# Residual add in the paired output projection of the mixer, and the statistics schedule at the start of the second feed-forward block

A Trainium2 kernel in Tile, reviewed for correctness before it was run.

## The reference

~~~python
import math
import jax, jax.numpy as jnp
from jax import lax
import numpy as np
D_MODEL = 1024
BATCH = 1
SEQ = 512
DEPTH = 1
CHUNK = 64
EPS = 1e-6
HG_HEADS = 8
HG_DK = 128
HG_DV = D_MODEL // HG_HEADS
HG_WIDTH_K = HG_HEADS * HG_DK
HG_WIDTH_V = HG_HEADS * HG_DV
GDN_QK_HEADS = 8
GDN_V_HEADS = 16
GDN_DK = 128
GDN_DV = 128
GDN_WIDTH_K = GDN_QK_HEADS * GDN_DK
GDN_WIDTH_V = GDN_V_HEADS * GDN_DV
CONV_K = 4
D_FF = 2816
IN_SIZES = (HG_WIDTH_K, HG_WIDTH_K, HG_WIDTH_V, HG_WIDTH_V,
            GDN_WIDTH_K, GDN_WIDTH_K, GDN_WIDTH_V, GDN_V_HEADS, GDN_V_HEADS, GDN_WIDTH_V,
            D_MODEL, D_MODEL)
IN_WIDTH = sum(IN_SIZES)
kernel_name = "hgrn2_gdn_gated_macaron_block"
def rmsnorm(x, g):
    xf = x.astype(jnp.float32)
    y = xf * lax.rsqrt(jnp.mean(xf * xf, axis=-1, keepdims=True) + EPS)
    return (y * g).astype(x.dtype)
def l2norm(x):
    return x * lax.rsqrt(jnp.sum(x * x, axis=-1, keepdims=True) + EPS)
def swiglu(x, w_in, w_out):
    a, b = jnp.split(x @ w_in, 2, axis=-1)
    return (jax.nn.silu(a) * b) @ w_out
def to_chunks(t, n_heads):
    B, S = t.shape[:2]
    t = t.reshape(B, S // CHUNK, CHUNK, n_heads, -1)
    return jnp.transpose(t, (0, 3, 1, 2, 4))
def from_chunks(t):
    B, H, NC, C, d = t.shape
    return jnp.transpose(t, (0, 2, 3, 1, 4)).reshape(B, NC * C, H, d)
def causal_short_conv(x, w):
    K = w.shape[0]
    S = x.shape[1]
    xp = jnp.pad(x, ((0, 0), (K - 1, 0), (0, 0)))
    return sum(xp[:, j:j + S] * w[j] for j in range(K))
def hgrn2_chunked(q, k, v, log_f):
    B, H, NC, C, DK = q.shape
    DV = v.shape[-1]
    b_cum = jnp.cumsum(log_f, axis=3)
    causal = jnp.tril(jnp.ones((C, C), dtype=bool))[:, :, None]
    def step(S, inp):
        q_c, k_c, v_c, b_c = inp
        inter = jnp.einsum('bhtk,bhkv->bhtv', q_c * jnp.exp(b_c), S)
        diff = b_c[:, :, :, None, :] - b_c[:, :, None, :, :]
        decay = jnp.exp(jnp.where(causal, diff, -jnp.inf))
        scores = jnp.einsum('bhtk,bhsk,bhtsk->bhts', q_c, k_c, decay)
        intra = jnp.einsum('bhts,bhsv->bhtv', scores, v_c)
        b_end = b_c[:, :, -1, :]
        k_to_end = k_c * jnp.exp(b_end[:, :, None, :] - b_c)
        S = jnp.exp(b_end)[..., None] * S + jnp.einsum('bhsk,bhsv->bhkv', k_to_end, v_c)
        return S, inter + intra
    S0 = jnp.zeros((B, H, DK, DV), jnp.float32)
    xs = (jnp.moveaxis(q, 2, 0), jnp.moveaxis(k, 2, 0), jnp.moveaxis(v, 2, 0), jnp.moveaxis(b_cum, 2, 0))
    _, o = lax.scan(step, S0, xs)
    return jnp.moveaxis(o, 0, 2)
def gated_delta_chunked(q, k, v, beta, g):
    B, H, NC, C, DK = q.shape
    DV = v.shape[-1]
    gam = jnp.cumsum(g, axis=-1)
    incl = jnp.tril(jnp.ones((C, C), dtype=bool))
    strict = jnp.tril(jnp.ones((C, C), dtype=bool), -1)
    diff = gam[..., :, None] - gam[..., None, :]
    Lmat = jnp.exp(jnp.where(incl, diff, -jnp.inf))
    kb = k * beta[..., None]
    A = jnp.where(strict, jnp.einsum('bhntk,bhnsk->bhnts', kb, k) * Lmat, 0.0)
    eye = jnp.eye(C, dtype=A.dtype)
    T = lax.linalg.triangular_solve(eye + A, jnp.broadcast_to(eye, A.shape),
                                    left_side=True, lower=True, unit_diagonal=True)
    u = jnp.matmul(T, v * beta[..., None])
    w = jnp.matmul(T, kb * jnp.exp(gam)[..., None])
    qk = jnp.einsum('bhntk,bhnsk->bhnts', q, k) * Lmat
    def step(S, inp):
        q_c, k_c, u_c, w_c, qk_c, gam_c = inp
        v_new = u_c - jnp.einsum('bhtk,bhkv->bhtv', w_c, S)
        o = (jnp.einsum('bhtk,bhkv->bhtv', q_c * jnp.exp(gam_c)[..., None], S)
             + jnp.einsum('bhts,bhsv->bhtv', qk_c, v_new))
        g_end = gam_c[..., -1]
        k_to_end = k_c * jnp.exp(g_end[..., None] - gam_c)[..., None]
        S = S * jnp.exp(g_end)[..., None, None] + jnp.einsum('bhsk,bhsv->bhkv', k_to_end, v_new)
        return S, o
    S0 = jnp.zeros((B, H, DK, DV), jnp.float32)
    xs = tuple(jnp.moveaxis(t, 2, 0) for t in (q, k, u, w, qk, gam))
    _, o = lax.scan(step, S0, xs)
    return jnp.moveaxis(o, 0, 2)
def hybrid_mixer(u, w_in, lb, hgrn_out_norm, conv_w, a_log, dt_bias, gdn_out_norm,
                 w_branch_hgrn, w_branch_gdn, w_out):
    B, S, _ = u.shape
    f32 = jnp.float32
    proj = (u @ w_in).astype(f32)
    offsets = np.cumsum(IN_SIZES)[:-1].tolist()
    (hq, hf, hi, hg, gq, gk, gv, ga, gb, gz, gate_h, gate_g) = jnp.split(proj, offsets, axis=-1)
    lb = lb.astype(f32)
    log_f = jnp.logaddexp(jnp.log(lb), jnp.log1p(-lb) + jax.nn.log_sigmoid(hf))
    k_h = -jnp.expm1(log_f)
    q_h = jax.nn.silu(hq) * HG_DK ** -0.5
    o_h = hgrn2_chunked(to_chunks(q_h, HG_HEADS), to_chunks(k_h, HG_HEADS),
                        to_chunks(hi, HG_HEADS), to_chunks(log_f, HG_HEADS))
    o_h = rmsnorm(from_chunks(o_h), hgrn_out_norm) * jax.nn.silu(hg).reshape(B, S, HG_HEADS, HG_DV)
    y_h = o_h.reshape(B, S, HG_WIDTH_V) @ w_branch_hgrn
    qkv = jax.nn.silu(causal_short_conv(jnp.concatenate([gq, gk, gv], axis=-1), conv_w))
    cq, ck, cv = jnp.split(qkv, [GDN_WIDTH_K, 2 * GDN_WIDTH_K], axis=-1)
    rep = GDN_V_HEADS // GDN_QK_HEADS
    q_g = l2norm(cq.reshape(B, S, GDN_QK_HEADS, GDN_DK)) * GDN_DK ** -0.5
    k_g = l2norm(ck.reshape(B, S, GDN_QK_HEADS, GDN_DK))
    q_g = jnp.repeat(q_g, rep, axis=2).reshape(B, S, GDN_V_HEADS * GDN_DK)
    k_g = jnp.repeat(k_g, rep, axis=2).reshape(B, S, GDN_V_HEADS * GDN_DK)
    beta = jax.nn.sigmoid(gb)
    g = -jnp.exp(a_log.astype(f32)) * jax.nn.softplus(ga + dt_bias)
    o_g = gated_delta_chunked(to_chunks(q_g, GDN_V_HEADS), to_chunks(k_g, GDN_V_HEADS),
                              to_chunks(cv, GDN_V_HEADS),
                              to_chunks(beta[..., None], GDN_V_HEADS)[..., 0],
                              to_chunks(g[..., None], GDN_V_HEADS)[..., 0])
    o_g = rmsnorm(from_chunks(o_g), gdn_out_norm) * jax.nn.silu(gz).reshape(B, S, GDN_V_HEADS, GDN_DV)
    y_g = o_g.reshape(B, S, GDN_WIDTH_V) @ w_branch_gdn
    y = jax.nn.sigmoid(gate_h) * y_h + jax.nn.sigmoid(gate_g) * y_g
    return (y @ w_out).astype(u.dtype)
def setup_inputs(seed: int = 0) -> dict:
    key = jax.random.key(seed)
    ks = jax.random.split(key, 20)
    f32 = jnp.float32
    L = DEPTH
    def dense(k, shape):
        return jax.random.normal(k, shape, f32) * shape[-2] ** -0.5
    def gain(k, shape):
        return 1.0 + 0.05 * jax.random.normal(k, shape, f32)
    A = jax.random.uniform(ks[8], (L, GDN_V_HEADS), f32, 1.0, 16.0)
    dt = jnp.exp(jax.random.uniform(ks[9], (L, GDN_V_HEADS), f32, math.log(1e-3), math.log(1e-1)))
    dt_bias = dt + jnp.log(-jnp.expm1(-dt))
    return {
        "x": jax.random.normal(ks[0], (BATCH, SEQ, D_MODEL), f32),
        "ffn1_norm": gain(ks[1], (L, D_MODEL)),
        "ffn1_w_in": dense(ks[2], (L, D_MODEL, 2 * D_FF)),
        "ffn1_w_out": dense(ks[3], (L, D_FF, D_MODEL)),
        "mix_norm": gain(ks[4], (L, D_MODEL)),
        "w_in": dense(ks[5], (L, D_MODEL, IN_WIDTH)),
        "hgrn_lb_logits": 0.5 * jax.random.normal(ks[6], (L + 1, HG_WIDTH_K), f32),
        "hgrn_out_norm": gain(ks[7], (L, HG_DV)),
        "gdn_conv_w": 0.5 * jax.random.normal(ks[10], (L, CONV_K, 2 * GDN_WIDTH_K + GDN_WIDTH_V), f32),
        "gdn_a_log": jnp.log(A),
        "gdn_dt_bias": dt_bias,
        "gdn_out_norm": gain(ks[11], (L, GDN_DV)),
        "w_branch_hgrn": dense(ks[12], (L, HG_WIDTH_V, D_MODEL)),
        "w_branch_gdn": dense(ks[13], (L, GDN_WIDTH_V, D_MODEL)),
        "w_out": dense(ks[14], (L, D_MODEL, D_MODEL)),
        "ffn2_norm": gain(ks[15], (L, D_MODEL)),
        "ffn2_w_in": dense(ks[16], (L, D_MODEL, 2 * D_FF)),
        "ffn2_w_out": dense(ks[17], (L, D_FF, D_MODEL)),
        "final_norm": gain(ks[18], (D_MODEL,)),
    }
def reference(x, ffn1_norm, ffn1_w_in, ffn1_w_out, mix_norm, w_in, hgrn_lb_logits,
              hgrn_out_norm, gdn_conv_w, gdn_a_log, gdn_dt_bias, gdn_out_norm,
              w_branch_hgrn, w_branch_gdn, w_out, ffn2_norm, ffn2_w_in, ffn2_w_out,
              final_norm):
    lb_all = jnp.cumsum(jax.nn.softmax(hgrn_lb_logits.astype(jnp.float32), axis=0), axis=0)
    h = x
    for l in range(DEPTH):
        h = h + 0.5 * swiglu(rmsnorm(h, ffn1_norm[l]), ffn1_w_in[l], ffn1_w_out[l])
        h = h + hybrid_mixer(rmsnorm(h, mix_norm[l]), w_in[l], lb_all[l], hgrn_out_norm[l],
                             gdn_conv_w[l], gdn_a_log[l], gdn_dt_bias[l], gdn_out_norm[l],
                             w_branch_hgrn[l], w_branch_gdn[l], w_out[l])
        h = h + 0.5 * swiglu(rmsnorm(h, ffn2_norm[l]), ffn2_w_in[l], ffn2_w_out[l])
    return rmsnorm(h, final_norm)
_drawn_inputs = setup_inputs
def setup_inputs(seed=0):
    import zlib
    import numpy as np
    out = dict(_drawn_inputs(seed))
    spreads = {}
    factors = {'hgrn_lb_logits': 3.155, 'hgrn_out_norm': 3.602, 'gdn_out_norm': 3.592, 'ffn2_norm': 3.122}
    for name, (base, spread) in spreads.items():
        noise = np.random.default_rng([zlib.crc32(name.encode()), seed]).standard_normal(out[name].shape)
        drawn = base * np.exp(spread * noise) if base else spread * noise
        out[name] = __import__('jax').numpy.asarray(drawn.astype(out[name].dtype))
    for name, factor in factors.items():
        out[name] = (out[name] * factor).astype(out[name].dtype)
    return out
~~~

## The kernel before

This version passed the check below.

Parts that the change does not touch are left out, as marked.

~~~python
from contextlib import ExitStack, nullcontext
import numpy as np
import concourse.bass as bass
import concourse.tile as tile
from concourse import mybir
F32 = mybir.dt.float32
F32R = mybir.dt.float32r
I32 = mybir.dt.int32
AF = mybir.ActivationFunctionType
ALU = mybir.AluOpType
PSUM = bass.MemoryType.PSUM
DRAM = bass.MemoryType.DRAM
P = 128
T = 512
NT = T // P
D = 1024
KD = D // P
FF = 2816
KF = FF // P
EPS = 1e-6
HH = 8
QH = 8
VH = 16
C_F1, C_MX, C_F2, C_FN, C_HN, C_GN, C_LB, C_CV = 0, 8, 16, 24, 32, 33, 34, 50
C_N = C_CV + 32 * 4
LEVELS = (1, 2, 4, 8, 16)
DENSE = (
# ... lines 28 to 31 left out
MERGE = (None, None, "a", "a", "b", "b", None, None)
WB = 6
RW, SW, COMB, LEAD = 8, 4, 8, 9
FOLD1 = (0, 0, 0, 0, 1), (0, 0, 1)
ORDER = [*range(4, 19), 20, 21, 0, 1, 2, 3, 19]
FLAT = [*range(6), *range(17, 22), 6, 7, 8], [*range(17, 22), *range(9)]
EXTRA = ((1, 3, 5, 7), (1, 3, 5, 7), (1, 3, 5, 7), (5, 7))
TA = 6
RB = 3
KEEP = 2
STAY = (15,)
CONVS = 7
SLACK = 0.8
OUT = 0, 1, (2, 3), (4, 5), 6, 7
TAIL = 3
TURN = 22
FRESH = 5
LAG = dict(raw=3.5, gb=6.5, nb=6, m=7, out=5.5, back=6, turn=5.5)
EASE = 2.5
TURNED = (0, 1)
SHIFT = 19
DEPTH = 3, 4
AGE = 3
LANES = {"a": 2, "b": 2, "d": 1, "e": 1}
WAIT = 4
# ... lines 57 to 121 left out
def body(tc, xT, cst, sqc, hmask, dta, w1o, w1a, w2a, wt, wn, wab, wbh, wbg, wo, w1b, w2b, gfin, y, dbg=None):
    nc = tc.nc
    pe, act, dve, pool, sp = nc.tensor, nc.scalar, nc.vector, nc.gpsimd, nc.sync
    ctx = ExitStack()
    cp = ctx.enter_context(tc.tile_pool(name="cp", bufs=1))
    wp = ctx.enter_context(tc.tile_pool(name="wp", bufs=1))
    psd = ctx.enter_context(tc.tile_pool(name="psd", bufs=2, space=PSUM))
    psc = ctx.enter_context(tc.tile_pool(name="psc", bufs=1, space=PSUM))
    dr = ctx.enter_context(tc.tile_pool(name="dr", bufs=1, space=DRAM))
    cp.tile([P, 96], F32, name="edge")
    h = cp.tile([P, KD, T], F32, name="h")
    uh = cp.tile([P, KD, T], F32R, name="uh")
    ul = cp.tile([P, KD, T], F32R, name="ul")
    acc = cp.tile([P, T], F32, name="acc")
    rbc = cp.tile([P, T], F32, name="rbc")
    cs = cp.tile([P, 256], F32, name="cs")
    sq = cp.tile([P, 3, P], F32, name="sq")
    ident, tri, strict = sq[:, 0], sq[:, 1], sq[:, 2]
    hm = cp.tile([P, 5, 64], F32, name="hm")
    dtab = cp.tile([P, 32], F32, name="dtab")[:16, :2]
    ones = cp.tile([P, P], F32, name="ones")
    dve.memset(ones, 1.0)
    mhalf = cp.tile([P, 16], F32, name="mhalf")
    dve.memset(mhalf, -0.5)
    rcols = cp.tile([P, 16], F32, name="rcol")
# ... lines 147 to 150 left out
    def pair(lane=None, off=0):
        taken[0] += 1
        n = "wv"[taken[0] % 2 if lane is None else lane]
        return halves(wp.tile([P, 1088], F32R, tag=n, name="wp", bufs=WB // 2), off)
    def slab(src):
        f = src.shape[-1]
        lo, hi = pair()
        raw = wp.tile([P, 512], F32, tag="raw", name="raw", bufs=RB)
# ... lines 159 to 167 left out
    def dense(src, nk, xs, m=P, n=T, lane=None):
        if lane is None:
            pt = psd.tile([P, T], F32, tag="mm", name="pmm")
        else:
            pt = psc.tile([P, T], F32, tag="p" + lane, name="pmm", bufs=LANES[lane])
# ... lines 173 to 189 left out
    def sqacc(kt, pl, tag="sw", bufs=SW, add=pool, place=None):
        if kt == 0:
            act.activation(acc, h[:, kt], AF.Square)
            return None
        s = pl.tile([P, T], F32, tag=tag, name="sqt", bufs=bufs) if place is None else place
        act.activation(s, h[:, kt], AF.Square)
        if kt < KD - 1:
            add.tensor_tensor(acc, acc, s, op=ALU.add)
        return s
    def stats(pl, *parts):
        def sums():
            pt = psc.tile([P, T], F32, tag="pd", name="pst")
# ... lines 202 to 205 left out
        def spread():
            pb = psc.tile([P, T], F32, tag="pd", name="pbc")
# ... lines 208 to 212 left out
    def root(pl, ss, out):
        n = ss.shape[1]
        v = rcols[:, 8:12]
        dve.tensor_scalar(v[:, :n], ss, 1.0 / D, EPS, op0=ALU.mult, op1=ALU.add)
        pool.tensor_tensor(out, v[:, :n], mhalf[:, :n], op=ALU.pow)
    class Raw:
        def __init__(self, src, readers=1, fast=False):
# ... lines 220 to 237 left out
    def stream(units, fp, spare, early, hooks, posts, hold=-1):
# ... lines 239 to 245 left out
        def loads():
            while waiting and room[0]:
# ... lines 248 to 252 left out
                r.tile = fp.tile([P, T], F32, name="rw", bufs=RW) if r.fast else \
                    wp.tile([P, T], F32, tag="raw", name="raw", bufs=RB)
# ... lines 255 to 258 left out
        def ahead(t, most):
# ... lines 260 to 273 left out
            for l in (1, 0):
                for _ in range(most):
# ... lines 276 to 288 left out
                    if units[i].fold is not None:
                        act.mul(lo, hi.bitcast(F32), -1.0)
                        pool.dma_start(lo, units[i].fold, accum_op=ALU.add)
                        for r in units[i].drop:
                            r.left -= 1
# ... lines 294 to 300 left out
        for t, u in enumerate(units):
            for f in hooks.get(t, ()):
                f()
            assert parts[t] and t not in fresh, t
# ... lines 305 to 309 left out
    def seven(src, fp, prod, fold=False, off=SHIFT):
        a11, a21, a22, a12 = (Raw(src(*x), r, True) for x, r in (((0, 0), 3), ((1, 0), 2), ((1, 1), 2), ((0, 1), 2)))
        v = {}
        def comb(n, x, y, op):
            def f():
                a, b = (z.tile if isinstance(z, Raw) else v[z] for z in (x, y))
                v[n] = fp.tile([P, T], F32, name="sw", bufs=SW)
# ... lines 317 to 334 left out
        return us
    def four(xo, bank):
        def prod(o):
            def run(hi, lo):
                pt, opens, closes = bank(o)
                for i in range(4):
                    k = slice(i * P, (i + 1) * P)
# ... lines 342 to 344 left out
    def fast(w, p, xo, fp, at, posts, gate, late):
        v, one = {}, (slice(0, 256), slice(256, 512))
        where = {0: ("m", 0), 2: ("a", 0), 3: ("a", 1), 1: ("b", 0), 4: ("b", 1), 5: ("n", 0), 6: ("n", 1)}
        def bank(o):
            n, c = where[o]
            if n not in v:
                v[n] = psc.tile([P, T], F32, tag="p" + n, name="px", bufs=LANES[n]) if n in LANES else \
                    psd.tile([P, T], F32, tag="mm", name="px")
# ... lines 353 to 373 left out
        for t, f in ((0, f0), (2, f2), (3, f3), (4, f4), (6, f6), (7, f7), (8 if p < KF - 1 else 9, f8)):
            posts.setdefault(at + t, []).append(f)
        return seven(lambda n, q: w[ORDER[p], n][:, q * 512:(q + 1) * 512], fp, four(xo, bank),
                     15 <= p < KF - 1 or p < 7)
    def fields(xs, off=0):
        return [[xs[:, off + (4 * o + 2 * i) * T:off + (4 * o + 2 * i + 2) * T].rearrange("p (a t) -> p a t", t=256)
                 for i in range(2)] for o in range(7)]
    def operands(c0, xs, rooms, start, hooks):
        xn = rooms["a"]
        t1, t2 = (x.rearrange("p a (b t) -> p (a b) t", t=256) for x in rooms["pairs"][2:4])
# ... lines 384 to 396 left out
        for t, fs in enumerate(work if start > 1 else (work[0][:2], [*work[0][2:], work[1][0]], work[1][1:], *work[2:])):
            hooks.setdefault(start + t, []).extend(fs)
        return xo
    def ffn(w1, w2, c0, after, slow, lead=None, last=None):
        with tc.tile_pool(name="ff", bufs=1) as fp, \
                tc.manual_schedule(engines={x.engine for x in (pe, act, dve, pool, sp)}):
            room = lambda n, m, dt=F32: fp.tile([P, m, T], dt, tag="room" + n, name="room" + n)
            rooms = dict(a=room("a", 8), pairs=[room(f"b{i}", 2 if i < 8 else 1) for i in range(0, 9, 2)])
            rooms["b"] = [rooms["pairs"][p // 2][:, p % 2] for p in range(9)]
            late = lambda n, dt=F32: fp.tile([P, 5 * 256 if n == "v" else T], dt, tag=n, name="l" + n, bufs=1)
            for n in ("v", "uu", "p1"):
                late(n)
            xs = fp.tile([P, 28 * T + 32], F32R, name="xs")
            spare = fp.tile([P, 1088], F32R, name="ws")[:, 32:]
            units, posts, hooks = [], {}, {}
            on = lambda t, f: posts.setdefault(t, []).append(f)
            mm = lambda: psd.tile([P, T], F32, tag="mm", name="pmm")
            lane = lambda x: lambda: psc.tile([P, T], F32, tag="p" + x, name="pmm", bufs=LANES[x])
            def gate(p, a, b):
                g = rooms["b"][p] if p < 9 else rooms["a"][:, p - 9] if p < 17 else \
                    fp.tile([P, T], F32, name="sw", bufs=SW)
                dve.tensor_tensor(g, a, b, op=ALU.mult)
                if p >= 17:
                    hi, lo = uh[:, 24 - p], ul[:, 24 - p]
                    act.copy(hi, g)
                    dve.tensor_tensor(lo, g, hi.bitcast(F32), op=ALU.subtract)
            def columns(pts, p, apart=False):
                v = []
                def scale(i):
                    def f():
                        pt = pts[i]()
                        if apart:
                            v.append(fp.tile([P, T], F32, name="sw", bufs=SW))
                        elif not v:
                            x = late("v")
                            v.extend((x[:, :T], x[:, T:2 * T]))
                        dve.tensor_tensor(v[i], pt, rbc, op=ALU.mult)
                    return f
                return (scale(0), scale(1), lambda: act.activation(v[0], v[0], AF.Silu), lambda: gate(p, *v))
            done = 0
            if lead is not None:
                pts, rest = opening(fp)
                lead()
                hooks[0] = [rest]
                for p in range(2):
                    f = columns([lambda x=x: x for x in pts[2 * p:2 * p + 2]], p, p == 1)
                    for t, x in zip((0, 0, 0, 1), f):
                        hooks.setdefault(t, []).append(x)
                done, start = 2, 1
            else:
                hooks[1], hooks[2] = ([f] for f in stats(fp, acc))
                start = 3
            for p in range(done, slow):
                us = []
                for n in range(2):
                    x, held = plain(w1[ORDER[p], n], KD, ux, lane("a" if lead is None else "b") if p == done and (lead is None or n == 0) else mm, fold=FOLD1[lead is None][p], roomy=lambda k: n if lead is not None or p else 0)
                    units += x
                    us.append((len(units) - 1, held))
                f = columns([lambda x=x: x["pt"] for _, x in us], p)
                on(max(us[0][0], start), f[0])
                on(us[1][0], f[1])
                on(us[1][0], f[2])
                hooks.setdefault(us[1][0] + 1, []).append(f[3])
            xo = operands(c0, xs, rooms, start, hooks)
            for p in range(slow, KF):
                units += fast(w1, p, xo, fp, len(units), posts, gate, late)
            end = len(units)
            parts = places(fp, rooms, xs, on, end, late, 0 if last is None else SHIFT)
            if last is None:
                down(w2, fp, rooms, xo, units, on, lane, mm, after, parts)
            else:
                last(w2, fp, rooms, fields(xs, SHIFT), units, on, parts)
            stream(units, fp, spare, *((2, hooks, posts) if last is None else (3, hooks, posts, 2)))
    def places(fp, rooms, xs, on, end, late, off):
        ra, rb = rooms["a"], rooms["b"]
        hl = {p: (uh[:, 24 - p], ul[:, 24 - p]) for p in range(17, KF)}
        def renew(i):
            x = fp.tile([P, 2, T], F32R, tag=f"roomb{i}", name=f"roomb{i}")
            return x[:, 0], x[:, 1]
        homes = {3: lambda: renew(0), 4: lambda: renew(2), 5: lambda: (late("uu", F32R), late("p1", F32R)),
                 6: lambda: renew(4), 7: lambda: (lambda x: (x[:, :T], x[:, T:2 * T]))(late("v", F32R)),
                 8: lambda: renew(6)}
        def split(p):
            def f():
                hi, lo = hl[p] = homes[p]() if p > 2 else (uh[:, p], ul[:, p])
                act.copy(hi, rb[p])
                dve.tensor_tensor(lo, rb[p], hi.bitcast(F32), op=ALU.subtract)
            return f
        for p, t in zip(range(9), (-6, -5, -4, -3, -2, 0, 1, 3, 4)):
            on(end + t, split(p))
        def block_of(q, c):
            return [ra[:, 4 * q + 2 * z:4 * q + 2 * z + 2, c:c + 256] for z in range(2)]
        b11, b12, b21, b22 = (block_of(q, c) for q in (0, 1) for c in (0, 256))
        t1, t2 = ([None] * 2 for _ in range(2))
# ... lines 491 to 499 left out
        def less(t, x, y):
            for z in range(2):
                if t[z] is None:
                    t[z] = fp.tile([P, T], F32, name="sw", bufs=SW).rearrange("p (b t) -> p b t", t=256)
# ... lines 504 to 509 left out
        return hl
    def down(w2, fp, rooms, xo, units, on, lane, mm, after, hl):
        end, ra = len(units), rooms["a"]
        def flat(d, ks, held, opens, closes, fold=False, roomy=False):
# ... lines 514 to 534 left out
        def block(j):
# ... lines 536 to 538 left out
            part = lambda a, b: w[:, a * 256:b * 256]
            def bank(o):
                b, c = where[o]
                if held[j][b] is None:
# ... lines 543 to 555 left out
            for t, f in ((2, e2), (3, e3), (5, e5), (6, e6)):
                on(at + t, f)
            units.extend(seven(lambda n, q: w2[2 * j + n][:, (14 + 4 * q) * P:(18 + 4 * q) * P], fp, four(xo, bank)))
        def close(d):
            def f():
                dve.scalar_tensor_tensor(h[:, d], held[d // 2][d % 2], 0.5, h[:, d], op0=ALU.mult, op1=ALU.add)
                after(d, fp, d > 5, ra[:, 6 + d % 2])
            return f
        def flatten(j, gs, **k):
# ... lines 565 to 582 left out
        for d in range(6):
            on(third + 2 + d, lambda d=d: prep(d, C_MX))
    def nextnorm(c0, spill=None, defer=False, **sqt):
        def after(d, pl, ready=True, place=None):
            if spill is not None:
                sp.dma_start(spill[d], h[:, d])
            if not defer and d == KD - 1:
                dve.tensor_tensor(acc, acc, sqacc(d, pl, place=place, **sqt), op=ALU.add)
            if c0 is not None and ready:
                prep(d, c0)
            if defer and d == KD - 1:
                act.activation(rbc, h[:, d], AF.Square)
            elif d < KD - 1:
                sqacc(d, pl, place=place, **sqt)
        return after
    def opening(pl):
        raws = {}
        def fetch(eng, kt, c=slice(0, 512)):
            if kt not in raws:
                raws[kt] = wp.tile([P, 512], F32, tag="raw", name="raw", bufs=RB)
# ... lines 603 to 614 left out
        pw = psc.tile([P, T], F32, tag="pe", name="pwarm", bufs=LANES["e"])
        for i in range(9):
            pe.matmul(pw[:, :P], ones, ones, start=True, stop=True)
        pts = [psd.tile([P, T], F32, tag="mm", name="pmm") for _ in range(2)]
        pts += [psc.tile([P, T], F32, tag="pa", name="pmm", bufs=LANES["a"]) for _ in range(2)]
# ... lines 620 to 634 left out
        for kt in range(KD):
# ... lines 636 to 646 left out
            if kt == KD - 1:
                dve.tensor_tensor(acc, acc, sqacc(kt, pl), op=ALU.add)
                sums, spread = stats(pl, acc)
            if kt:
                products(kt - 1, {2: sums} if kt == KD - 1 else {})
# ... lines 652 to 655 left out
    def last(w2, fp, rooms, xo, units, on, hl):
        end, ends, ra = len(units), 14 - TAIL, rooms["a"]
        pts, wide, gain = {}, {}, (acc, rbc)
        sums = tri[:, :16]
        kept, turns = [], []
# ... lines 661 to 670 left out
        hn = dr.tile([KD, P, T], F32, name="hn")
# ... lines 672 to 688 left out
        def bank(x, name):
            return psd.tile([P, T], F32, tag="mm", name=name) if x == "m" else \
                psc.tile([P, T], F32, tag="p" + x, name=name, bufs=LANES[x])
        def banks(c):
            if c == 0:
                for r in range(2):
                    wide[3, r, 0] = bank("ab"[r], "px")
            for t, x in enumerate(("deab", "mmab")[c]):
                pts[t, c] = bank(x, "pnat")
        def product(k, c, t, hi, lo, opens=False, closes=False):
            ts = slice(t * P, (t + 1) * P)
# ... lines 700 to 714 left out
        def block(c):
            at = len(units)
            where = {0: (2, 0), 2: (2, 1), 4: (3, 0), 1: (3, 1), 3: (0, 0), 6: (0, 1), 5: (1, 0)}
            def prod(z):
                def make(o):
                    def run(hi, lo):
                        b, half = where[o]
                        for r in range(2):
                            if b == 2 and (b, r, c) not in wide:
                                wide[b, r, c] = bank(("mm", "de")[c][r], "px")
                            if b == 3 and (b, r, c) not in wide:
                                wide[b, r, c] = bank("ab"[r], "px")
                            pt = pts[r + 2 * b, c] if b < 2 else wide[b, r, c]
                            rs = slice(r * P, (r + 1) * P)
# ... lines 729 to 737 left out
            def sum_(r):
                def f():
                    x = wide[2, r, c]
                    act.copy(w[r][:, :256], x[:, :256])
                    u[r] = fp.tile([P, T], F32, name="sw", bufs=SW)[:, :256]
# ... lines 743 to 758 left out
            for z in range(2):
                units.extend(seven(lambda n, q: w2[28 + 8 * c + 4 * z + 2 * n + q], fp, prod(z), off=0))
        def square(q, t, c):
            x = fp.tile([P, T], F32, name="sw", bufs=SW)
# ... lines 763 to 770 left out
        def finish():
# ... lines 772 to 784 left out
            def root(t):
                ms = sums[:, 8 + t:9 + t]
                dve.scalar_tensor_tensor(ms, sums[:, t:t + 1], 4 * EPS, sums[:, 4 + t:5 + t], op0=ALU.add, op1=ALU.add)
                pool.tensor_tensor(ms, ms, mhalf[:, :1], op=ALU.pow)
            for t in range(NT):
                for k, hi, lo in kept:
# ... lines 791 to 815 left out
    hd = dr.tile([KD, P, T], F32, name="hd")
    ffn(w1a, w2a, C_F1, nextnorm(C_MX, hd), 5, lead=lead)
    if dbg is not None and "h1" in dbg:
        sp.dma_start(dbg["h1"], h)
    with tc.tile_pool(name="mp", bufs=1) as mp:
        mixer(tc, mp, locals())
    if dbg is not None and "h2" in dbg:
        sp.dma_start(dbg["h2"], h)
    ffn(w1b, w2b, C_F2, None, 3, last=last)
    ctx.close()
def mixer(tc, mp, e):
    nc = tc.nc
    pe, act, dve, pool, sp = nc.tensor, nc.scalar, nc.vector, nc.gpsimd, nc.sync
    cs, ident, tri, strict, hm, ones, mhalf = (e[k] for k in ("cs", "ident", "tri", "strict", "hm", "ones", "mhalf"))
    uh, ul, rbc, rcols, rcol, h = (e[k] for k in ("uh", "ul", "rbc", "rcols", "rcol", "h"))
    psc, dr, dense, slab, wp, mm3, ux, hd, dbg = (
        e[k] for k in ("psc", "dr", "dense", "slab", "wp", "mm3", "ux", "hd", "dbg"))
    wt, wn, wab, wbh, wbg, wo, dta, psd = (e[k] for k in ("wt", "wn", "wab", "wbh", "wbg", "wo", "dtab", "psd"))
    def ps(name, lane="d"):
        return psc.tile([P, T], F32, tag="p" + lane, name=name, bufs=LANES[lane])
# ... lines 836 to 841 left out
    def alloc(tag, bufs):
        def f(name, shape=(P, T), dt=F32):
            return mp.tile(list(shape), dt, tag=tag, name=name, bufs=bufs)
        return f
    op = [alloc(f"op{i}", 1) for i in range(8)]
    ta = alloc("ta", TA)
    tm = alloc("tm", 6)
    places = {}
# ... lines 850 to 857 left out
    lm = mp.tile([P, 8, 8], F32, name="lm")
# ... lines 859 to 864 left out
    cf = mp.tile([P, 8, 8], F32, name="cf")
# ... lines 866 to 870 left out
    nat = mp.tile([P, NT, 64], F32, name="nat")
    g_nat = nat[:, :, 0:16]
    beta = nat[:, :, 32:48]
    gx = mp.tile([P, 5, NT, 16], F32, name="gx")
    gam, gend, eg, eend, ek = (gx[:, i] for i in range(5))
    gtd = dr.tile([16, T], F32, name="gtd")
    md = dr.tile([KD, P, T], F32, name="md")
    td = dr.tile([2 * KD, P, T], F32, name="td")
    od = dr.tile([VH, P, T], F32, name="od")
    D = Desk(wx0=1, wx1=1, wx2=1, wx3=1, mm=2, a=2, b=2, d=1, e=1, ta=TA, tm=6, thg=1, raw=RB, w=WB, n2=2, gz=2, fs=1, ut=1, t=3, kn=3, gm=1,
             qm=2, gb=2, ln=1, mi=3, mt=3, at=4, vb=4, t64=2, on=2, ft=1, x=1, we=1, w_=1, s=3)
    V = lambda n: ("use", "DVE", 0.21 + 0.001 * n)
    A = lambda n: ("use", "ACT", 0.2 + 0.0009 * n)
    T_ = lambda n: ("use", "PE", n)
    S = ("use", "SP", 0.4)
# ... lines 886 to 891 left out
    def decays(pab):
        dt_b, a_log = dta[:, 0:1], dta[:, 1:2]
        ab = h[:64, 0]
        yield "use", "POOL", .6
        pool.memset(ab, 0.0)
        z = h[:64, 1]
        z2 = h[:16, 2]
# ... lines 899 to 1031 left out
    def h_head(i):
# ... lines 1033 to 1055 left out
        def keys(li, kv, fv, hh):
            yield "use", "POOL", .88
            pool.tensor_tensor(kv[:, :, 0], kv[:, :, 0], bc(fv[:, :, 1], hh), op=ALU.mult)
            D.fire(("ke", i, li))
        def fill(li, hh, pl_):
# ... lines 1061 to 1180 left out
        yield "use", "POOL", 1.2
        pool.tensor_tensor(rho, rho, mhalf[:, :NT], op=ALU.pow)
        yield "lag", EASE
        for c in range(NT):
# ... lines 1185 to 1242 left out
    def bounce(name, x, out, tag=None):
        yield S
        scr = dr.tile([P, T], F32, name=name)
# ... lines 1246 to 1305 left out
    def g_n(u, st):
# ... lines 1307 to 1319 left out
        yield "use", "POOL", 1.2, 1
        pool.tensor_tensor(rk, rk, mhalf[:, :4], op=ALU.pow)
        yield "lag", EASE
        s8 = lambda i: v3(sm[:, i], NT)
# ... lines 1324 to 1362 left out
    def g_b(u, st):
        n2 = st["n2"]
        nb = dr.tile([4, 8, 32, 32], F32, name=f"nb{u}")
# ... lines 1366 to 1382 left out
        for j in range(31):
            n, w = 31 - j, j // 4 + 1
            yield "use", "POOL", .78 + .0045 * n * w
            tv = v3(places["fm"]("fm", (P, 96))[:, :n * w], n)
            pool.tensor_tensor(tv, bc(m[:, j + 1:, j], w), t[:, j:j + 1, :w].to_broadcast([P, n, w]), op=ALU.mult)
            pool.tensor_tensor(t[:, j + 1:, :w], t[:, j + 1:, :w], tv, op=ALU.add)
        D.fire(("P", u))
    def g_w(u, i, st):
# ... lines 1391 to 1395 left out
    def g_inv(u, st):
# ... lines 1397 to 1410 left out
        for b in range(2):
            r = slice(32 * b, 32 * b + 32)
            for i in range(2):
                yield A(128)
                act.copy(t64[64 * i + 32 * b:64 * i + 32 * b + 32, :, r], tp[r, 4 * i:4 * i + 4])
        qs = e["acc"]
        lo, hi = slice(0, 64), slice(64, 128)
        def level32():
# ... lines 1419 to 1464 left out
    def g_rec(u, st):
# ... lines 1466 to 1555 left out
        yield "use", "POOL", 1.4
        pool.tensor_tensor(rho, rho, mhalf[:, :8], op=ALU.pow)
        yield "lag", EASE
        ons = []
# ... lines 1560 to 1689 left out
            yield A(512), lambda z=z, a=a: act.copy(a, z)
            yield V(512), lambda z=z, a=a, b=b: dve.tensor_tensor(b, z, a.bitcast(F32), op=ALU.subtract)
    def sevens(j):
        def fetch(n, q):
            r = places["vb"]("wr")
            sp.dma_start(r, wo[2 * j + n][:, q * T:q * T + T])
            return r
        lo, hi = slice(0, 256), slice(256, 512)
        moving = {0: lambda i: (ms[i], lo), 3: lambda i: (ms[4 + i], lo), 5: lambda i: (ms[4 + i], hi),
                  1: lambda i: (crossed[i][0], lo), 4: lambda i: (crossed[i][0], hi),
                  6: lambda i: (crossed[i][1], lo), 2: lambda i: (crossed[i][1], hi)}
        a11, a21, a22, a12 = (fetch(*x) for x in ((0, 0), (1, 0), (1, 1), (0, 1)))
        bank = [ps("px", x) for x in "abde"]
        where = {3: (0, lo), 5: (0, hi), 6: (1, lo), 0: (2, lo), 2: (2, hi), 1: (3, lo), 4: (3, hi)}
        def comb(x, y, f):
            z = places["kn"]("ws")
            with tc.high_priority():
                dve.tensor_tensor(z, x, y, op=f)
            return z
        def product(o, x):
            wl, wh = e["pair"](off=SHIFT)
            with tc.high_priority():
                act.copy(wh, x)
                dve.tensor_tensor(wl, x, wh.bitcast(F32), op=ALU.subtract)
            b, c = where[o]
            for i in range(4):
                k, (m, t) = slice(i * P, i * P + P), moving[o](i)
                mm3(bank[b][:, c], wh[:, k], wl[:, k], m[0][:, t], m[1][:, t], i == 0, i == 3)
        product(0, a11)
        s1 = comb(a21, a22, ALU.add)
        s2 = comb(s1, a11, ALU.subtract)
        product(2, s2)
        w = places["n2"]("wv", (P, 4 * 256))
        u = places["x"]("wu", (P, 256))
        act.mul(w[:, :256], bank[2][:, lo], 0.5)
        dve.scalar_tensor_tensor(u, bank[2][:, hi], 0.5, w[:, :256], op0=ALU.mult, op1=ALU.add)
        product(3, a12)
        product(1, s1)
        product(4, comb(a11, a21, ALU.subtract))
        uu, b4, u4 = (y.rearrange("p (a t) -> p a t", t=256) for y in (w[:, 256:768], bank[3], u))
        dve.scalar_tensor_tensor(uu, b4, 0.5, u4.to_broadcast([P, 2, 256]), op0=ALU.mult, op1=ALU.add)
        dve.scalar_tensor_tensor(w[:, 768:], bank[3][:, lo], 0.5, w[:, 512:768], op0=ALU.mult, op1=ALU.add)
        for n in range(2):
            hr = ta("hr")
            sp.dma_start(hr, hd[2 * j + n])
            dve.tensor_tensor(h[:, 2 * j + n], hr, w[:, n * T:n * T + T], op=ALU.add)
        product(6, a22)
        product(5, comb(a12, s2, ALU.subtract))
        for n, c in ((1, lo), (0, slice(0, T))):
            d = 2 * j + n
            dve.scalar_tensor_tensor(h[:, d, c], bank[n][:, c], 0.5, h[:, d, c], op0=ALU.mult, op1=ALU.add)
        return 2 * j, 2 * j + 1
    def merged(d):
        yield "on", ("K", 7) if d < 2 else "projected", ("y", d), ("t", d), ("t", 8 + d), *([("ms", d - 3)] if d > 2 else [])
        yield "get", "mi", 1
        mi, tg = places["kn"]("mi"), places["vb"]("mt")
        yield S
        sp.dma_start(mi, md[d])
        yield S
        sp.dma_start(tg, td[d])
        g = stay.get(8 + d)
        if g is None:
            yield "get", "ta", 1
            g = ta("mg")
            yield S
            sp.dma_start(g, td[8 + d])
        yield "lag", LAG["back"]
        yield V(512)
        dve.scalar_tensor_tensor(mi, tg, 1.0, mi, op0=ALU.add, op1=ALU.mult)
        yield "on", ("wbg", d)
        yield *V(512), 1
        gt = g
        dve.scalar_tensor_tensor(gt, gt, 1.0, pts[d], op0=ALU.add, op1=ALU.mult)
        D.put("a" if d in (2, 3) else "mm")
        yield V(512)
        g = h[:, d]
        dve.tensor_tensor(g, gt, mi, op=ALU.add)
        D.put("mi")
        D.put("ta")
        if dbg is not None and "m" in dbg:
            sp.dma_start(dbg["m"][:, d], g)
        yield A(512)
        ab = op[d]("m", (P, 2, T), F32R)
        a, b = ms[d] = ab[:, 0], ab[:, 1]
        act.copy(a, g)
        yield V(512)
        dve.tensor_tensor(b, g, a.bitcast(F32), op=ALU.subtract)
        D.fire(("ms", d))
        if 4 <= d < 7:
            for need, f in pieces(d - 4):
                yield need
                f()
    def closing():
        for d, q in wbgs:
# ... lines 1784 to 1787 left out
            for j in range(4):
# ... lines 1789 to 1791 left out
                if k == 0:
                    pts[d] = ps("pmm", "a") if d in (2, 3) else psd.tile([P, T], F32, tag="mm", name="pmm")
# ... lines 1794 to 1803 left out
    G = {"kq": [hv[:, i].rearrange("p (c a b) -> p c a b", c=NT, a=2) for i in range(3)]}
# ... lines 1805 to 1809 left out
    def claim(name, tag, n, shape, zero=False):
        G.setdefault(name, [])
        yield "on", ("free", tag)
        for j in range(n):
            yield "get", "w_" if tag == "w" else tag, 1
            G[name].append(pl(tag, shape))
            if zero:
                yield "use", "POOL", 1.0
                pool.memset(G[name][-1], 0.0)
            if tag == "fs":
                D.fire("m")
            else:
                D.fire((name, j))
    def second():
        yield "on", "decays"
        yield "use", "POOL", 1.0
        G["ut1"] = hv[:, 3].rearrange("p (s b) -> p s b", s=8)
        pool.memset(G["ut1"], 0.0)
        D.fire(("ut", 1))
    def more():
# ... lines 1830 to 1839 left out
        G["ut2"] = ex(5, P, 8, P)
        pool.memset(G["ut2"], 0.0)
        D.fire(("ut", 2))
        e_ = ex(7, P, 4, 256)
# ... lines 1844 to 1875 left out
    def loader():
        n = 0
        while todo or gates:
# ... lines 1879 to 1886 left out
            for q, src in enumerate(weights(*x)):
# ... lines 1888 to 1890 left out
                raw = wp.tile([P, 512], F32, tag="raw", name="raw", bufs=RB)
# ... lines 1892 to 1894 left out
        for d, q in wbgs:
            yield "get", "raw", 1
            yield S
            raw = wp.tile([P, 512], F32, tag="raw", name="raw", bufs=RB)
# ... lines 1899 to 1936 left out
    def product():
        for n in range(len(todo) + len(gates) + len(line)):
# ... lines 1939 to 1941 left out
            if k == "B":
# ... lines 1943 to 1946 left out
                for t in range(NT):
                    yield "get", "mm", 1
                    for kt in range(KD):
# ... lines 1950 to 1954 left out
                        if kt == 0:
                            pt = psd.tile([P, T], F32, tag="mm", name="pnat")
# ... lines 1957 to 1963 left out
            if k == "D":
                yield "get", "mm", 1
                yield "on", ("slab", (x, 0))
                for kt in range(KD):
                    yield T_(.46)
                    if kt == 0:
                        pt = psd.tile([P, T], F32, tag="mm", name="pmm")
# ... lines 1971 to 1978 left out
            for q in range(2):
                yield "on", ("slab", (x, q))
                hi, lo = made[x, q]
                for j in range(4):
# ... lines 1983 to 1988 left out
                    if kt == 0:
                        pt = psd.tile([P, T], F32, tag="mm", name="pmm")
# ... lines 1991 to 2008 left out
    def norm():
        acc = e["acc"]
        yield "get", "d", 1
        yield "lag", 7.6
        yield T_(.9)
        pt = ps("pst")
        for i in range(NT):
            c = slice(i * P, (i + 1) * P)
            pe.matmul(pt[:, i:i + 1], acc[:, c], ones[:, :1], start=True, stop=True)
        yield V(4)
        v = rcols[:, 4:8]
        dve.tensor_scalar(v, pt[:, :4], 1.0 / (KD * P), EPS, op0=ALU.mult, op1=ALU.add)
        D.put("d")
        yield "use", "POOL", 1.2
        pool.tensor_tensor(rcol, v, mhalf[:, :4], op=ALU.pow)
        yield "get", "d", 1
        yield T_(.9)
# ... lines 2026 to 2032 left out
    G["tp"] = [places["tp"]("gtp", (P, 8, 32))]
    D.start((0,), norm())
    for i in range(KD):
        D.start((1, -1, i), renorm(i))
    D.start((3, -1), loader())
    D.start((9,), product())
    for i in range(8):
        D.start((2, i), h_head(i))
    for i in range(4):
        D.start((2, i), h_pair(i))
    for name, tag, n, shape in (("kn", "kn", 3, tb), ("qm", "qm", 2, tb), ("n2", "n2", 2, big),
                                ("gz", "gz", 2, (P, NT, 256)), ("at", "at", 4, tb), ("vb", "vb", 4, tb),
                                ("m", "fs", 1, (P, 32, 32)), ("t0", "ft", 1, (P, 32, 8)), ("t12", "ln", 1, (P, 2, 32, 8)), ("x", "x", 1, col),
                                ("we", "we", 1, col), ("w", "w", 1, col)):
        D.start((6, 0), claim(name, tag, n, shape))
    D.start((6, 0), claim("ut", "ut", 1, (P, 8, P), True))
    D.start((6, 0), claim("t64", "t64", 2, (P, 4, 64), True))
    D.start((6, 0), second())
    D.start((6, 0), more())
    for u in range(8):
        D.start((5, u), g_e(u, st[u]))
        D.start((4, u), g_n(u, st[u]))
        D.start((4, u, 2), g_w(u, 0, st[u]))
        D.start((4, u, 3), g_w(u, 1, st[u]))
        D.start((3, u), g_inv(u, st[u]))
        D.start((2, u), g_rec(u, st[u]))
    homes = [([("E", 7)], "gb", two("gb", "gb")), ([("R", 4)], None, two("at", "at")),
             ([("N", 7)], None, two("gm", "qm")), ([("R", 5)], None, two("at", "at")), ([("I", 6)], None, one("n2")),
             ([("P", 7)], None, one("fs")), ([("K", 6)], None, one("ut")), ([("I", 7)], None, one("n2")),
             ([("I", 7)], None, two("t64", "t64"))]
    homes += [([], None, lambda i=i: (uh[:, i], ul[:, i])) for i in range(5)]
    for k, (wait, get, make) in enumerate(homes):
        D.start((7, k), operand(k, wait, get, make))
    for d in range(8):
        D.start((6, d, 1), merged(d))
    with tc.manual_schedule(engines={x.engine for x in (pe, act, dve, pool, sp)}):
        D.run()
    if dbg is not None and "og" in dbg:
        for i in range(16):
            sp.dma_start(dbg["og"][:, i], od[i])
    for need, f in pieces(3):
        f()
    after = e["nextnorm"](C_F2, tag="ta", bufs=TA)
    for step in OUT:
        if isinstance(step, tuple):
            for d in sevens(step[0] // 2):
                after(d, mp)
            continue
        hr = ta("hr")
        sp.dma_start(hr, hd[step])
        pt = dense(wo[step], KD, lambda k: ms[k])
        dve.scalar_tensor_tensor(h[:, step], pt, 0.5, hr, op0=ALU.mult, op1=ALU.add)
        after(step, mp)
def _kpn(w):
    return w.reshape(-1, P, w.shape[1]).transpose(1, 0, 2)
def _cols(w):
    k, n = w.shape
    return np.ascontiguousarray(w.reshape(k // P, P, n // P, P).transpose(2, 1, 0, 3)).reshape(n // P, P, k)
def _pairs(w):
    k, n = w.shape
    return np.ascontiguousarray(w.reshape(k // P, P, n // 256, 256).transpose(2, 1, 0, 3)).reshape(n // 256, P, 2 * k)
def layout(i):
    f = {k: np.asarray(v) for k, v in i.items()}
    x = f["x"].reshape(T, D)
    per = lambda v: v.reshape(-1, P).T
    conv = f["gdn_conv_w"][0]
    cst = np.concatenate([
        per(f["ffn1_norm"][0]), per(f["mix_norm"][0]), per(f["ffn2_norm"][0]), per(f["final_norm"]),
        per(f["hgrn_out_norm"][0]), per(f["gdn_out_norm"][0]),
        per(f["hgrn_lb_logits"][0]), per(f["hgrn_lb_logits"][1]),
        conv.reshape(4, 32, P).transpose(2, 1, 0).reshape(P, 128)], axis=1)
    a = np.arange(P)
    sqc = np.stack([np.eye(P), a[:, None] <= a[None, :], a[None, :] < a[:, None]], 1)
    hmask = np.zeros((P, 9, 64))
    for l, hh in enumerate(LEVELS):
        g, b = np.divmod(np.arange(64), hh)
        hmask[:, l] = (a[:, None] >= 2 * hh * g) & (a[:, None] < 2 * hh * g + hh)
    eye4 = np.eye(32).reshape(32, 8, 4).transpose(2, 0, 1)
    hmask[:, 5:] = np.tile(np.repeat(eye4, 8, axis=0), (4, 1, 1)).reshape(P, 4, 64)
    w_in = f["w_in"][0]
    off = np.cumsum([0, 1024, 1024, 1024, 1024, 1024, 1024, 2048, 16, 16, 2048, 1024, 1024])
    part = [w_in[:, off[j]:off[j + 1]] for j in range(12)]
    wt = np.concatenate([_cols(part[j]) for j in (0, 1, 4, 5, 6, 10, 11, 9)])
    vg = np.stack([_pairs(part[j]).reshape(4, P, KD, 256) for j in (2, 3)], 3)
    wn = vg.reshape(4, P, 2, 2048).transpose(0, 2, 1, 3).reshape(8, P, 2048)
# ... lines 2118 to 2142 left out
def kernel(**inputs):
# ... lines 2144 to 2147 left out
    args = [nc.dram_tensor(n, a.shape, F32, kind="ExternalInput").ap() for n, a in arrays.items()]
    args.append(nc.dram_tensor("y", (NT, P, D), F32, kind="ExternalOutput").ap())
# ... lines 2150 to 2154 left out
~~~

## The change

The paired output projection no longer loads the saved residual into a staging tile and adds it on the Vector engine. It builds the projection result directly in `h` from the PSUM banks and `w`, then lets an accumulating DMA from `hd` add the residual. The sum of squares for the next norm moves from GpSimd to the Vector engine, since GpSimd now generates those DMA descriptors. Because `acc` is finished later, the norm statistics of the second feed-forward block and everything keyed on `start` move one unit later.

~~~diff
--- before.py
+++ after.py
@@ -443,10 +443,10 @@
                     for t, x in zip((0, 0, 0, 1), f):
                         hooks.setdefault(t, []).append(x)
                 done, start = 2, 1
             else:
-                hooks[1], hooks[2] = ([f] for f in stats(fp, acc))
-                start = 3
+                hooks[2], hooks[3] = ([f] for f in stats(fp, acc))
+                start = 4
             for p in range(done, slow):
                 us = []
                 for n in range(2):
                     x, held = plain(w1[ORDER[p], n], KD, ux, lane("a" if lead is None else "b") if p == done and (lead is None or n == 0) else mm, fold=FOLD1[lead is None][p], roomy=lambda k: n if lead is not None or p else 0)
@@ -1728,17 +1728,14 @@
         product(4, comb(a11, a21, ALU.subtract))
         uu, b4, u4 = (y.rearrange("p (a t) -> p a t", t=256) for y in (w[:, 256:768], bank[3], u))
         dve.scalar_tensor_tensor(uu, b4, 0.5, u4.to_broadcast([P, 2, 256]), op0=ALU.mult, op1=ALU.add)
         dve.scalar_tensor_tensor(w[:, 768:], bank[3][:, lo], 0.5, w[:, 512:768], op0=ALU.mult, op1=ALU.add)
-        for n in range(2):
-            hr = ta("hr")
-            sp.dma_start(hr, hd[2 * j + n])
-            dve.tensor_tensor(h[:, 2 * j + n], hr, w[:, n * T:n * T + T], op=ALU.add)
         product(6, a22)
         product(5, comb(a12, s2, ALU.subtract))
+        act.copy(h[:, 2 * j + 1, hi], w[:, 768:])
         for n, c in ((1, lo), (0, slice(0, T))):
-            d = 2 * j + n
-            dve.scalar_tensor_tensor(h[:, d, c], bank[n][:, c], 0.5, h[:, d, c], op0=ALU.mult, op1=ALU.add)
+            dve.scalar_tensor_tensor(h[:, 2 * j + n, c], bank[n][:, c], 0.5, w[:, n * T:n * T + c.stop], op0=ALU.mult, op1=ALU.add)
+            pool.dma_start(h[:, 2 * j + n], hd[2 * j + n], accum_op=ALU.add)
         return 2 * j, 2 * j + 1
     def merged(d):
         yield "on", ("K", 7) if d < 2 else "projected", ("y", d), ("t", d), ("t", 8 + d), *([("ms", d - 3)] if d > 2 else [])
         yield "get", "mi", 1
@@ -2071,9 +2068,9 @@
         for i in range(16):
             sp.dma_start(dbg["og"][:, i], od[i])
     for need, f in pieces(3):
         f()
-    after = e["nextnorm"](C_F2, tag="ta", bufs=TA)
+    after = e["nextnorm"](C_F2, tag="ta", bufs=TA, add=dve)
     for step in OUT:
         if isinstance(step, tuple):
             for d in sevens(step[0] // 2):
                 after(d, mp)
~~~

## The check

The check is the build for the chip, then a run in the instruction-level simulator with its race detector on. The run must end, and the outputs must be finite and agree with the reference within bounds. The ways it can end:

A. it passes
B. a data race: two accesses to the same memory (SBUF, PSUM or DRAM) that nothing orders, a PSUM bank conflict among them
C. a semaphore race: a wait that different increments can meet, or an increment or clear that is not ordered with a wait and can change what the wait sees
D. deadlock or hang: instructions wait on each other for ever, whether the build finds the cycle, the simulator stops, or the run times out
E. NaN or inf turns up in an output or on the way
F. wrong values: finite, but they differ from the reference by more than the check allows
G. a read of memory that was never written or still holds another tile's data, or an access out of bounds
H. the build refuses the kernel: no space, an operand or instruction that the hardware rules do not allow, or a check of the builder such as low-precision accumulation
I. the chip stops the program with an error

## The review, before the run

**Statistics schedule in `ffn`, least trusted.** `hooks[2], hooks[3] = ...` and `start = 4` apply when `lead is None`, which is the second feed-forward. Units are streamed in order: hooks of t, the unit, then posts of t.

`w1[ORDER[p], n]` is [128, 1024], since `fast` slices it with q = 0, 1 by 512. One unit carries one 512-column hi/lo pair. The body of `plain` is not shown, but 1024/512 gives two units per call.

With `done = 0`, p = 0 therefore has `us[0][0] = 1` and `us[1][0] = 3`. The old `start = 3` fits this, because `max(1, 3)` falls exactly on the post of unit 3.

The four steps of `columns` for p = 0 are placed as follows:
- `on(max(us[0][0], start), f[0])`: previously post 3, now post 4.
- `on(us[1][0], f[1])` and `on(us[1][0], f[2])`: post 3, unchanged.
- `hooks.setdefault(us[1][0] + 1, []).append(f[3])`: hook 4, unchanged.

Before, post 3 held f0, f1, f2 in that order. Now the order is f1, f2 (post 3), f3 (hook 4), f0 (post 4).

f1 creates the tile with `x = late("v")` and writes only `v[1]`, columns 512 to 1023. f2 is `act.activation(v[0], v[0], AF.Silu)`, which reads columns 0 to 511. Their only writer, `dve.tensor_tensor(v[i], pt, rbc, op=ALU.mult)` with i = 0, has not been issued. f3 then gates with that content, and f0 writes `v[0]` too late for any reader.

The block runs under `tc.manual_schedule` for all five engines, so program order stands. Dependency tracking cannot order a read after a write that is traced later.

The bytes under `v[0]` were used by the first feed-forward and the mixer, so they most likely still belong to an earlier tile and the simulator refuses the read. For p = 1, `us[0][0] = 5` exceeds 4, so that column is unaffected.

`rbc` itself is in time: `spread` at hook 3 precedes f1 at post 3.

**Operands.** Hooks from `operands` shift by one unit. The fast units start at 12, and the last operand hook is unlikely to pass its consumer. Not fully visible.

**Arithmetic in `sevens`.** Safe.
- n = 1 uses `c = lo`, so the slice is `w[:, 512:768]`, and `act.copy` fills the upper half from `w[:, 768:]`.
- n = 0 uses `w[:, 0:512]`.
- These are the same terms as before, with `hd` added last. Only the rounding order changes.

**Accumulating DMA.** `pool.dma_start(h[:, 2 * j + n], hd[2 * j + n], accum_op=ALU.add)` is issued from GpSimd, as the Trainium skill's DMA page requires for accumulation. Both sides are F32 [128, 512]. The same form already runs on `lo` in `stream`. Both halves of each `h` slice are written before it, and `after` reads the slice later, so tracked dependencies order it. `hd` was spilled in the first feed-forward and is not written again.

**PSUM.** Banks 0 and 1 are read after products 3, 5 and 6. Each `scalar_tensor_tensor` has one PSUM input. `act.copy` reads only SBUF.

**Slots.** `w` now lives until the last bank read, but there are two `sevens` calls and `n2` has two slots. `ta` pressure falls by two tiles per call.

**`add=dve`.** It passes through `**sqt` to `sqacc`, which has that parameter. All later additions into `acc` are on one engine and tracked.

**`h` as scratch.** The `ms[d]` splits read `h[:, d]` before the new writes; this write-after-read hazard is tracked.

Chances: A 9%, B 3%, C 1%, D 3%, E 6%, F 5%, G 69%, H 3%, I 1%.

Forecast: G.

## The result

The version read memory that it had not written, or went out of bounds.

~~~text
RuntimeError: Attempt to read data for sbuf tensor lv_14131 (id: 1865) accessed memory that's potentially conflicting with
  - wq_13469 (line 844, 
~~~

## The repair

A later version passed the same check. Against the failing version:

~~~diff
--- before.py
+++ after.py
@@ -448,21 +448,22 @@
                 start = 4
             for p in range(done, slow):
                 us = []
                 for n in range(2):
                     x, held = plain(w1[ORDER[p], n], KD, ux, lane("a" if lead is None else "b") if p == done and (lead is None or n == 0) else mm, fold=FOLD1[lead is None][p], roomy=lambda k: n if lead is not None or p else 0)
                     units += x
                     us.append((len(units) - 1, held))
                 f = columns([lambda x=x: x["pt"] for _, x in us], p)
                 on(max(us[0][0], start), f[0])
-                on(us[1][0], f[1])
-                on(us[1][0], f[2])
-                hooks.setdefault(us[1][0] + 1, []).append(f[3])
+                t = max(us[1][0], start)
+                on(t, f[1])
+                on(t, f[2])
+                hooks.setdefault(t + 1, []).append(f[3])
             xo = operands(c0, xs, rooms, start, hooks)
             for p in range(slow, KF):
                 units += fast(w1, p, xo, fp, len(units), posts, gate, late)
             end = len(units)
             parts = places(fp, rooms, xs, on, end, late, 0 if last is None else SHIFT)
             if last is None:
                 down(w2, fp, rooms, xo, units, on, lane, mm, after, parts)
             else:
                 last(w2, fp, rooms, fields(xs, SHIFT), units, on, parts)
~~~

## Why

The fault is in the `else` branch of `ffn`, taken when `lead is None`, the second feed-forward. The change moved the statistics to `hooks[2], hooks[3]` and set `start = 4`. In the loop below, only the first column step follows `start`: `on(max(us[0][0], start), f[0])`. The other three are tied to the second half's last unit: `on(us[1][0], f[1])`, `on(us[1][0], f[2])` and the hook at `us[1][0] + 1`.

For p = 0 the second half ends at unit 3. `plain` is left out, but the runs fix that number if the order of the steps is what counts. With `start = 3` the order was right, so `us[1][0]` is at least 3. With `start = 4` it broke, so it is below 4.

Before the change, post 3 held f0, f1, f2 in that order and hook 4 held f3. After it, the order is:

1. post 3, f1: `v` is empty, so `x = late("v")` makes the tile. The multiply writes `v[1]`, columns 512 to 1023. This first write gives the tile its slot.
2. post 3, f2: `act.activation(v[0], v[0], AF.Silu)` reads columns 0 to 511. Nothing has written them for this tile.
3. hook 4, f3: `gate(p, *v)`.
4. post 4, f0: the multiply that should have filled `v[0]`.

The message fits step 2. `late` names its tiles `"l"+n`, so `lv_14131` is such a "v" tile. Counting from the omission mark, line 844 is `return mp.tile(list(shape), dt, tag=tag, name=name, bufs=bufs)`, so `wq_13469` is a mixer tile. The unwritten half of `lv` still held its bytes, and the simulator refused the read.

No dependency tracking can help, because the write is traced after the read. It can only be held back behind that read.

The repair sets `t = max(us[1][0], start)` and uses it for f1, f2 and f3. For p = 0, t is 4: post 4 holds f0, f1, f2 and hook 5 holds f3. Now `v[0]` is written before Silu reads it.

This is a cure, not a silenced check, since the data order is restored. It also keeps the uses of the single "v" slot in order. At two units per `plain` call, the next column (p = 1, units 5 and 7) writes it at post 5, after hook 5 has run f3. For p = 1 and p = 2, and for the first feed-forward with `start = 1`, the `max` changes nothing.

Every line of the repair serves this fault. The accumulating DMA from `hd`, the rewritten end of `sevens`, `add=dve` and the later statistics hooks all stay as the change wrote them, and the later version passed. None of them had to change.

The message is cut off and does not name the reading instruction. That it is the Silu of step 2 follows from program order and from what the repair touches. `late("v", F32R)` in `places` makes a tile of the same name, but the repair does not touch it. The runs do not show whether the later statistics were worth having.

## On a chip

On a chip this would most likely give silently wrong values: Silu and the gate would use leftover mixer bytes for one 128-wide slice of the second feed-forward's hidden layer, and the right product would land only after its readers. This rests on the order of issue in the code. No run on a chip is shown, and nothing shown says the hardware would object to the read.

## The review in hindsight

The review was right, on the cause as well as the letter. The deciding step was listing which `columns` steps follow `start` and which follow `us[1][0]`, then writing out both orders with numbers: "Now the order is f1, f2 (post 3), f3 (hook 4), f0 (post 4)."

It had to infer two units per `plain` call from the weight's width, and it checked that against the old `start = 3`, which fits exactly. It also read the unwritten half correctly: bytes of an earlier tile. Its account of the accumulating DMA, the PSUM banks and `add=dve` as safe is borne out as far as this check goes, since the repaired version keeps them and passes.

## What to carry to other kernels

When a start index in a hand-placed schedule moves by one, list every step keyed on it and every step keyed on something else, and recompute the order at the smallest trip, where a `max` changes which side wins. When a producer is clamped to a later time, check that each of its consumers still comes after it, by the same clamp or otherwise, and check the order of steps that land on the same trip. Where two closures share a lazily made tile, check what happens if the second runs first: here it made the tile quietly and left the first one's half unwritten.
